# A change to a kernel

A Trainium2 kernel in raw Bass. Each change is traced through the code before it is run; then its result is given, and at the end why.

## The inputs

From the reference program:

~~~python
D_MODEL = 1024
BATCH = 1
SEQ = 256
DEPTH = 1
MIX_WIDTH = 256
CONV_K = 3
GMLP_GROUPS = 4
GMLP_CHUNK = 128
HEAD_DIM = 64
SB_HEADS = MIX_WIDTH // HEAD_DIM
FOX_HEADS = MIX_WIDTH // HEAD_DIM
Q_BLOCK = 128
N_BRANCH = 4
FFN_HIDDEN = -(-8 * D_MODEL // (3 * 256)) * 256
EPS = 1e-6
IN_SPLIT_SIZES = (MIX_WIDTH, MIX_WIDTH, MIX_WIDTH, 2 * MIX_WIDTH, MIX_WIDTH, MIX_WIDTH, MIX_WIDTH,
                  MIX_WIDTH, MIX_WIDTH, MIX_WIDTH, FOX_HEADS, N_BRANCH * D_MODEL)
N_IN = sum(IN_SPLIT_SIZES)
GRID_W = 64
CTX_LEN = 256
N_HEADS = 8
HEAD_DIM_2 = D_MODEL // 16
QK_W = N_HEADS * 2 * HEAD_DIM_2
V_W = N_HEADS * 2 * HEAD_DIM_2
ATTN_SCALE = HEAD_DIM_2 ** -0.5
ROT_FREQS = HEAD_DIM_2 // 4
ROPE_BASE = 10000.0
LAMBDA_STD = 0.1
F_GROUPS = 4
F_GROUP_DIM = D_MODEL // 8
F_W = F_GROUPS * F_GROUP_DIM
Q_OFF = 0
K_OFF = Q_OFF + QK_W
V_OFF = K_OFF + QK_W
F_OFF = V_OFF + V_W
GA_OFF = F_OFF + F_W
GF_OFF = GA_OFF + D_MODEL
PROJ_W = GF_OFF + D_MODEL
N_GROUPS = 4
def setup_inputs(seed=0):
    out = dict(first_inputs(seed))
    for name, value in second_inputs(seed + 1).items():
        if name != "x":
            out[name + "_2"] = value
    return out
def setup_inputs(seed=0):
    import zlib
    import numpy as np
    out = dict(_drawn_inputs(seed))
    spreads = {}
    factors = {'gmlp_ln_g': 5.027,
     'gmlp_ln_b': 8.0,
     'fox_q_norm_g': 7.164,
     'fox_k_norm_g': 6.886,
     'b_mod_2': 3.91,
     'norm1_g_2': 8.0,
     'norm2_g_2': 7.775,
     'lam_q1_2': 64.0,
     'lam_k1_2': 64.0,
     'lam_q2_2': 6.037,
     'lam_k2_2': 5.57,
     'subln_g_2': 8.0,
     'b_router_group_2': 8.0,
     'b_router_expert_2': 8.0,
     'final_g_2': 8.15}
    for name, (base, spread) in spreads.items():
        noise = np.random.default_rng([zlib.crc32(name.encode()), seed]).standard_normal(out[name].shape)
        drawn = base * np.exp(spread * noise) if base else spread * noise
        out[name] = __import__('jax').numpy.asarray(drawn.astype(out[name].dtype))
    for name, factor in factors.items():
        out[name] = (out[name] * factor).astype(out[name].dtype)
    return out
~~~

## The kernel

This version passes the check below. Parts that the changes do not touch are left out, as marked.

~~~python
from contextlib import ExitStack
import numpy as np
import concourse.bass as bass
from concourse import mybir
F32 = mybir.dt.float32
F32R = mybir.dt.float32r
ALU = mybir.AluOpType
ACT = mybir.ActivationFunctionType
AX = mybir.AxisListType
P = 128
D = 1024
SEQ = 256
KT = D // P
TT = SEQ // P
# ... lines 15 to 19 left out
HD = 64
HEADS2 = 8
NEXP = 16
PER_GROUP = 4
GROUPS = NEXP // PER_GROUP
WIN = 64
GROUP_SLOTS = PER_GROUP * WIN
PAIRS = NEXP // 2
# ... lines 28 to 30 left out
COL = 512
SLOT = 4 * COL
RING = 4
LATE_RING = 15
FIRST = 2
# ... lines 36 to 41 left out
def shape_tables():
    i = np.arange(P)
    parts = {}
# ... lines 45 to 73 left out
    parts["rev"] = np.tile(np.array([4.0, 3.0, 2.0, 1.0]), (P, 1))
    parts["rev16"] = np.tile(np.arange(16.0, 0.0, -1.0), (P, 1))
    parts["first_slot"] = np.tile(np.arange(NEXP) * WIN, (P, 1))
    parts["group_slot"] = np.tile(np.arange(GROUPS) * GROUP_SLOTS, (P, 1))
    parts["slots"] = np.tile(np.arange(GROUP_SLOTS), (P, 1))
    at, start = {}, 0
    for name, a in parts.items():
        at[name] = (start, a.shape[1])
        start += a.shape[1]
    return np.concatenate(list(parts.values()), 1).astype(np.float32), at
TABLES, TABLE_AT = shape_tables()
# ... lines 85 to 140 left out
def plan_units(chunks):
    pieces, units, of_chunk = [], [], []
    for c, (name, src) in enumerate(chunks):
# ... lines 144 to 149 left out
        for k0 in range(0, ks, per_piece):
            kn = min(per_piece, ks - k0)
            pieces.append(dict(chunk=c, k0=k0, ks=kn, n=n, units=[]))
            for k in range(k0, k0 + kn, per_unit):
                pieces[-1]["units"].append(len(units))
                of_chunk[c].append(len(units))
                units.append(dict(piece=len(pieces) - 1, chunk=c, k0=k, ks=min(per_unit, k0 + kn - k), n=n, maker=maker))
# ... lines 157 to 166 left out
    return pieces, units, of_chunk
def block_pair_kernel(nc, a, out):
    chunks = plan_chunks(a)
    pieces, units, units_of = plan_units(chunks)
# ... lines 171 to 177 left out
    with ctx:
        def sb(name, shape, dt=F32):
            return ctx.enter_context(nc.sbuf_tensor(name, shape, dt))
        sems = {}
        def sem(name):
            if name not in sems:
# ... lines 184 to 189 stand in the diff
        w_hi = sb("w_hi", [P, UNITS * UNIT], F32R)
        w_lo = sb("w_lo", [P, UNITS * UNIT], F32R)
# ... lines 192 to 198 stand in the diff
        qk_g = sb("qk_g", [P, 2, HD])
        junk_head = sb("junk_head", [P, P])
        bs = sb("bs", [P, 2, P])
# ... lines 202 to 208 left out
        PG = ctx.enter_context(nc.psum_tensor("gemm_ps", [P, 4, 512], F32))
        PM = ctx.enter_context(nc.psum_tensor("mix_ps", [P, 4, 512], F32))
        def at(start, *dims):
            n = int(np.prod(dims))
            v = arena[:, start:start + n]
            if len(dims) == 1:
                return v
            names = "abcd"[:len(dims)]
            return v.rearrange(f"p ({' '.join(names)}) -> p {' '.join(names)}", **dict(zip(names, dims)))
        def tab(name, *dims):
            s, n = TABLE_AT[name]
# ... lines 220 to 231 left out
        ident = tab("ident")
# ... lines 233 to 246 left out
        XN = at(11800, TT, D)
        JUNK = at(14872, D)
# ... lines 249 to 254 left out
        QT = at(0, KT, SEQ)
        KTT = at(2048, KT, 2 * SEQ)
        V2 = at(6144, 4, D)
        SG2 = at(10240, 2, TT, D)
        O = at(14336, TT, D)
# ... lines 260 to 265 left out
        CTX = at(6144, TT, D)
        JUNK_CTX, X3_ROWS = at(10248, D), at(12288, TT, D)
        JUNK2 = at(18432, D)
        MODROWS, SILU_B = at(8192, 2, COL), at(9216, KT, 32)
        SILU_E, SPREAD, MODROW = at(0, KT, 32), at(256, P), at(384, COL)
        G1 = at(1024, D)
        Y = at(2048, TT, D)
        XN3 = at(4096, TT, D)
        G2 = at(6144, D)
        JUNK3 = at(0, D)
# ... lines 276 to 279 left out
        FINAL = at(18432, D)
        wr = at(7168, KT, 20)
        JUNK4 = at(6144, D)
        IOTA = at(7328, GROUP_SLOTS)
# ... lines 284 to 295 stand in the diff
        four = acts[:, 8192:10240].rearrange("p (h k q) -> p h k q", h=2, k=4)
        def hidden_at(r):
            return acts[:, 4096 * r:4096 * (r + 1)].rearrange("p (b h k q) -> p b h k q", b=2, h=2, k=4)
        ss = st[:, 0:16]
        rs = st[:, 16:32]
        x4_sums, x4_r = st[:, 10:14], st[:, 28:30]
        gm = st[:, 32:64]
        fs = st[:, 64:160]
        ds = st[:, 160:208]
# ... lines 305 to 311 stand in the diff
            q = pieces[i]
            s = i % RING * SLOT
            return ring[:, s:s + q["ks"] * q["n"]].rearrange("p (k n) -> p k n", k=q["ks"])
        def raw_unit(u):
            unit = units[u]
            k = unit["k0"] - pieces[unit["piece"]]["k0"]
# ... lines 318 to 322 left out
        landed = [sem(f"landed{s}") for s in range(RING)]
        hi_made = sem("hi_made")
        lo_made = {"dve": sem("lo_by_vector"), "pool": sem("lo_by_gpsimd")}
        late_homes = [at(16384, SLOT), at(8192, SLOT)]
        late_homes += [late[:, SLOT * i:SLOT * (i + 1)] for i in (8, 4, 5, 0, 1, 2, 3, 6, 7)]
        late_homes += [ring[:, SLOT * i:SLOT * (i + 1)] for i in range(RING)]
        first_homes = [at(14336, SLOT), at(10240, SLOT)]
        after_attention, after_fo, after_ao, after_out2, after_all = (0, 1), (2,), (3, 4), range(5, 11), range(11, 15)
        def late_raw(f):
# ... lines 332 to 344 stand in the diff
        def down_made_wait(eng, e):
            eng.wait_ge(late_used, late_at["down", e, 1] + 1)
        def landed_wait(eng, i):
            eng.wait_ge(landed[i % RING], 16 * (i // RING + 1))
        def after(u, n=3):
# ... lines 350 to 352 left out
        def make_hi(act, u):
# ... lines 354 to 357 left out
            nc.scalar.activation(part(w_hi, u), raw_unit(u), ACT.Copy).then_inc(hi_made, 1)
        def make_lo(eng, u):
            unit = units[u]
            eng.wait_ge(hi_made, unit["split"] + 1)
            eng.tensor_tensor(part(w_lo, u), raw_unit(u), part(w_hi, u), ALU.subtract).then_inc(lo_made[unit["maker"]], 1)
# ... lines 363 to 379 left out
        def pair_wait(eng, p, bank):
            eng.wait_ge(made[p % 2], 2 * (p // 2) + 1 + bank)
        def pair_free_wait(eng, p):
            if p >= 2:
                eng.wait_ge(freed[p % 2], 2 * (p // 2))
# ... lines 385 to 389 left out
        DOWN, TURNED = PG[:, 2 * second_pair, :], PG[:, 2 * second_pair + 1, :]
# ... lines 391 to 429 left out
        def whole_chunk(half, k=KT):
# ... lines 431 to 433 left out
        def _(sp):
# ... lines 435 to 471 left out
            for i, q in enumerate(pieces):
# ... lines 473 to 479 left out
                sp.dma_start(raw(i), src).then_inc(landed[i % RING], 16)
# ... lines 481 to 488 left out
            for f in range(FIRST + LATE_RING, len(late_order)):
                sp.wait_ge(late_used, f - LATE_RING + 1)
# ... lines 491 to 505 left out
            for t in range(TT):
                sp.wait_ge(sem("out_ready"), t + 1)
                sp.dma_start(out[0, t * P:(t + 1) * P, :], XN3[:, t, :]).then_inc(sem("out_sent"), 16)
            sp.wait_ge(sem("out_sent"), 16 * TT)
        @block.gpsimd
        def _(pool):
            def load(dst, src, name, n=16):
                pool.dma_start(dst, src).then_inc(sem(name), n)
# ... lines 514 to 581 left out
        def _(pe):
# ... lines 583 to 637 left out
            nc.tensor.transpose(PM[:, 0, 0:N_ROWS], VROWS[0:N_ROWS, :], ident[0:N_ROWS, 0:N_ROWS]).then_inc(sem("consts_turned"), 1)
# ... lines 639 to 686 left out
            def weigh(w, v, o, name):
                for hd in range(HEADS1):
                    r, j = HD * (hd % 2), hd // 2
                    dst = o[r:r + HD, j * SEQ:(j + 1) * SEQ]
# ... lines 691 to 775 left out
            def modulation_cols(c):
                p = mod_step(c)
                pe.wait_ge(sem("mod_row"), c + 1)
                for m in range(4):
                    own = MODROWS[:, c % 2, m * P:(m + 1) * P] if c < 4 else MODROWS[:, c % 2, :].rearrange("q (p k) -> q k p", k=4)[:, m, :]
# ... lines 781 to 922 left out
            def mod_spread(name, c):
# ... lines 924 to 928 left out
                mm(bank(p, 1), ident[0:4, j:j + 1].to_broadcast([4, P]), BROWS[0:4, :], start=False, stop=True).then_inc(made[p % 2], 1)
# ... lines 930 to 948 left out
            def x4_turn(t, k0, k1):
                for k in range(k0, k1):
                    last = nc.tensor.transpose(turned_to("x4", k)[:, t * P:(t + 1) * P], spaced(x[:, t, :], k), ident)
# ... lines 952 to 956 left out
            def logits(k0, k1):
                for k in range(k0, k1):
                    for t in range(TT):
                        last = mm(PM[:, 0, t * 20:(t + 1) * 20], XT[:, k, t * P:(t + 1) * P], wr_scaled[:, k, :],
                                  start=(k == 0 and t == 0), stop=(k == KT - 1), skip_group_check=True)
# ... lines 962 to 984 left out
            mm(PM[:, 1, 0:NEXP], before, SELECTED[:, 0, :], start=True, stop=True)
            mm(PM[:, 1, NEXP:2 * NEXP], ones, SELECTED[:, 0, :], start=True, stop=False)
            mm(PM[:, 1, NEXP:2 * NEXP], before, SELECTED[:, 1, :], start=False, stop=True).then_inc(sem("ranks"), 1)
# ... lines 988 to 1006 stand in the diff
                    pe.wait_ge(sem("hidden_rows"), 2 * (e - 1))
                for k in range(KT):
# ... lines 1009 to 1014 left out
                    slots = XF[g % 2][:, k, j * WIN:(j + 1) * WIN]
                    gates = mm(up_bank(e)[0:WIN, :], slots, late_raw(fg)[:, k % 4, :], start=(k == 0), stop=(k == KT - 1), skip_group_check=True)
                    ups = mm(up_bank(e)[WIN:P, :], slots, late_raw(fu)[:, k % 4, :], start=(k == 0), stop=(k == KT - 1), skip_group_check=True)
                    if k % 4 == 3:
# ... lines 1019 to 1030 stand in the diff
                    last = nc.tensor.transpose(TURNED[:, j * P:(j + 1) * P], HROW[:, e % 2, j * P:(j + 1) * P], ident)
                last.then_inc(sem("hidden_turned"), 1)
# ... lines 1033 to 1040 stand in the diff
                        late_wait(pe, f)
                    h = HIDDEN[:, e % 2, k % 2, k // 2 * WIN:(k // 2 + 1) * WIN]
                    for half in range(2):
                        last = mm(DOWN[half * WIN:(half + 1) * WIN, :], h, late_raw(f)[:, k % 2, half * COL:(half + 1) * COL],
                                  start=(k == 0), stop=(k == 3), skip_group_check=True)
# ... lines 1046 to 1066 stand in the diff
                    if s == 0:
                        pair_free_wait(pe, step["mod_g2"] + 3)
# ... lines 1069 to 1081 stand in the diff
                    down_product(s - 1)
            for t in range(TT):
                scatter(PAIRS - 1, t)
# ... lines 1085 to 1090 stand in the diff
                last.then_inc(sem("rest_x_turned"), 1)
                pe.wait_ge(sem("rest_x"), 1)
                for i in range(TT * NEXP):
                    t = i // NEXP
# ... lines 1095 to 1102 left out
                    for k in range(4):
                        own = REST_HROW[:, k // 2 * SEQ:(k // 2 + 1) * SEQ].rearrange("q (p k) -> q k p", k=2)[:, k % 2, :]
                        last = nc.tensor.transpose(PG[:, 2, k * P:(k + 1) * P], own, ident)
# ... lines 1106 to 1113 left out
        def _(act):
            A = nc.scalar.activation
            chain = [0]
            def link(ins):
                chain[0] += 1
                ins.then_inc(sem("act_chain"), 1)
                act.wait_ge(sem("act_chain"), chain[0])
# ... lines 1121 to 1128 left out
            def take(p, b, out, fn=ACT.Copy, src=None, **kw):
                pair_wait(act, p, b)
                A(out, bank(p, b) if src is None else src, fn, **kw).then_inc(freed[p % 2], 1)
# ... lines 1132 to 1136 left out
            def cols(name, r, full, scale=None, shift=None):
# ... lines 1138 to 1154 left out
                else:
                    A(place[:, r, 0, 4:KT, :], full[:, 4:KT, :], ACT.Copy).then_inc(cols_act, 1)
# ... lines 1157 to 1176 left out
            A(SQ, bank(p + 2, 1), ACT.Copy).then_inc(sem("stick_qk"), 1)
# ... lines 1178 to 1181 left out
            A(SK, bank(p + 3, 0), ACT.Copy).then_inc(sem("stick_qk"), 1)
# ... lines 1183 to 1185 left out
            A(SV, bank(p + 3, 1), ACT.Copy).then_inc(sem("stick_v"), 1)
# ... lines 1187 to 1192 left out
            for t in range(TT):
                pair_wait(act, p + 5, t)
                link(A(FV[:, t, :], bank(p + 5, t)[:, 0:MIX], ACT.Copy))
                A(FR[:, t, :], bank(p + 5, t)[:, MIX:MIX + 4], ACT.Copy).then_inc(freed[(p + 5) % 2], 1)
# ... lines 1197 to 1201 left out
            def fox_T():
                act.wait_ge(sem("fox_turned"), 1)
                link(A(FT[:, 0:2, :], PM[:, 0, :], ACT.Copy))
                A(FT[:, 2:4, :], PM[:, 1, :], ACT.Copy).then_inc(sem("fox_T"), 1)
# ... lines 1206 to 1234 left out
            def mod_copy(c):
# ... lines 1236 to 1239 left out
                A(MODROWS[:, c % 2, :], bank(p, 0), ACT.Copy).then_inc(sem("mod_row"), 1)
# ... lines 1241 to 1292 left out
            for j in range(8):
# ... lines 1294 to 1299 left out
                A(RAW[:, j % 2, :, :], bank(p, j % 2), ACT.Copy).then_inc(sem("rope_raw"), 1)
# ... lines 1301 to 1309 left out
            for t in range(TT):
                pair_wait(act, p, t)
                A(FN[:, t, :], bank(p, t), ACT.Copy).then_inc(sem("four_rows"), 1)
                act.wait_ge(sem("four_rows"), t + 1)
                act.nop().then_inc(freed[p % 2], 1)
            for g in range(4):
# ... lines 1316 to 1318 left out
                A(DT[:, g % 2, :], PM[:, g % 2, :], ACT.Copy).then_inc(sem("four_A"), 1)
            N = HEADS2 * TT
            def head_rows(m):
                hd, t = m // TT, m % TT
                act.wait_ge(sem("heads_made"), m + 1)
                A(O[:, t, hd * P:(hd + 1) * P], head_slot(m), ACT.Copy).then_inc(sem("heads_rows"), 1)
# ... lines 1325 to 1328 left out
            for n in range(N):
# ... lines 1330 to 1335 left out
                for c in range(2):
                    A(PP[:, n % 2, c, :], PM[:, c, :], ACT.Exp, scale=HD ** -0.5, bias=ds[:, 16 + 2 * (n % 2) + c:17 + 2 * (n % 2) + c],
                      accum_out=ds[:, 20 + 2 * (n % 2) + c:21 + 2 * (n % 2) + c]).then_inc(sem("probs"), 1)
                if n % 4 == 3:
                    c = n // 4
                    for t in range(TT):
                        take(step["g2"] + c, t, SG2[:, c // 2, t, c % 2 * COL:(c % 2 + 1) * COL], ACT.Tanh, scale=0.5)
# ... lines 1343 to 1348 left out
            def gate_row(n):
# ... lines 1350 to 1352 left out
                A(MODROW, bank(gate_steps[n], 0), ACT.Copy).then_inc(sem("gate_row"), 1)
            gate_row(0)
            cols("heads", 0, HEADS_T, scale=lambda k: feat("subln_g_2"))
            hi_for("ao", 1)
            cols("y2", 1, Y_T, scale=lambda k: 0.5)
# ... lines 1358 to 1366 left out
                      accum_out=x4_sums[:, n:n + 1]).then_inc(sem("x4_squares"), 1)
            act.wait_ge(sem("x4_turned"), 3)
            A(XT[:, 6:8, :], PM[:, 3, :].rearrange("p (k q) -> p k q", k=2), ACT.Copy).then_inc(sem("x4_by_scalar"), 1)
# ... lines 1370 to 1376 stand in the diff
                for i in range(2):
                    k = 2 * q + i
                    A(XF[g % 2][:, k, :], gathered_to(g, q)[:, i * GROUP_SLOTS:(i + 1) * GROUP_SLOTS], ACT.Identity,
                      scale=modT[:, 3, k, 0:1], bias=modT[:, 2, k, 0:1]).then_inc(sem("xf_ready"), 1)
            gate_row(3)
            for q in range(4):
                gathered(0, q)
            act.wait_ge(sem("route_d"), 1)
            A(ms[:, 80:88], ms[:, 72:80], ACT.Exp).then_inc(sem("route_e"), 1)
            A(ms[:, 90:92], ms[:, 88:90], ACT.Exp).then_inc(sem("route_e"), 1)
            for s in range(NEXP + 1):
                if s < NEXP:
# ... lines 1389 to 1391 left out
                    A(SL[WIN:P, s % 2, :], up_bank(s)[0:WIN, :], ACT.Silu).then_inc(sem("exp_silu"), 1)
                if s < NEXP - PER_GROUP:
                    gathered(s // PER_GROUP + 1, s % PER_GROUP)
                if s >= 1:
# ... lines 1396 to 1404 stand in the diff
                for i in range(TT * NEXP):
                    act.wait_ge(sem("rest_up"), i + 1)
# ... lines 1407 to 1410 left out
        def _(dve):
            V_ = nc.vector
            chain = [0]
            def link(ins):
                chain[0] += 1
                ins.then_inc(sem("vec_chain"), 1)
                dve.wait_ge(sem("vec_chain"), chain[0])
# ... lines 1418 to 1422 left out
            def norm_rows(name, src, dst, g_turn):
                j = NORM[name]
                for t in range(TT):
                    s, r = ss[:, 2 * j + t:2 * j + t + 1], rs[:, 2 * j + t:2 * j + t + 1]
                    dve.wait_ge(squares, 2 * j + t + 1)
                    inv_sqrt(V_.tensor_scalar(r, s, 1.0 / D, EPS, ALU.mult, ALU.add))
                    ins = V_.tensor_scalar(dst[:, t, :], src[:, t, :], r, None, ALU.mult)
# ... lines 1430 to 1441 left out
            def split(dst_hi, dst_lo, src, last_sem):
                link(V_.tensor_copy(dst_hi, src))
                V_.tensor_tensor(dst_lo, src, dst_hi, ALU.subtract).then_inc(sem(last_sem), 1)
            def cols(name, r, full, scale=None, shift=None):
                j = TURN[name]
                for k in range(4):
# ... lines 1448 to 1450 left out
                    if scale is None:
# ... lines 1452 to 1463 left out
                V_.tensor_tensor(place[:, r, 1, 0:4, :], full[:, 0:4, :], place[:, r, 0, 0:4, :], ALU.subtract).then_inc(cols_dve, 1)
                dve.wait_ge(cols_act, j + 1)
                V_.tensor_tensor(place[:, r, 1, 4:KT, :], full[:, 4:KT, :], place[:, r, 0, 4:KT, :], ALU.subtract).then_inc(cols_dve, 1)
            def modulation(c):
# ... lines 1468 to 1471 left out
                dst = modT[:, part, 4 * half:4 * half + 4, :]
# ... lines 1473 to 1528 left out
            for n in range(2):
                hv = heads[:, :, n * HEADS1:(n + 1) * HEADS1, :]
                for t in range(TT):
                    ins = V_.tensor_tensor(hv[:, t], hv[:, t], qk_g[:, n, :].unsqueeze(1).to_broadcast([P, HEADS1, HD]), ALU.mult)
# ... lines 1533 to 1548 left out
            link(V_.tensor_tensor(T1, T1, tab("strict_neg").unsqueeze(1).to_broadcast([P, 4, 384]), ALU.add))
# ... lines 1550 to 1553 left out
            V_.tensor_tensor(T1, T1, PM[:, :, 0:384], ALU.subtract).then_inc(sem("stick_logw"), 1)
# ... lines 1555 to 1559 left out
            for j in range(2):
                ins = V_.tensor_tensor(y4[:, j], m4[:, j], bs[:, j, :].unsqueeze(1).to_broadcast([P, TT, P]), ALU.add)
# ... lines 1562 to 1593 left out
            for half in range(2):
                for n in range(4):
                    p = step["branch"] + 4 * half + n
                    for t in range(TT):
# ... lines 1598 to 1605 left out
                        else:
# ... lines 1607 to 1609 left out
                            ins = V_.tensor_tensor(m, m, tmp, ALU.add)
# ... lines 1611 to 1671 left out
            for j in range(8):
                dst = QT[:, 2 * j:2 * j + 2, :] if j < 4 else KTT[:, 2 * (j - 4):2 * (j - 4) + 2, SEQ:2 * SEQ]
# ... lines 1674 to 1679 left out
                V_.tensor_tensor(dst, dst, rot, ALU.add).then_inc(sem("rope_done"), 1)
# ... lines 1681 to 1686 left out
            for n in range(N):
# ... lines 1688 to 1700 left out
                V_.scalar_tensor_tensor(PP[:, n % 2, 0, :], PP[:, n % 2, 0, :], ds[:, 12:13], PP[:, n % 2, 1, :],
                                        ALU.mult, ALU.subtract).then_inc(sem("diff"), 1)
# ... lines 1703 to 1705 left out
            link(V_.tensor_copy(SPREAD, tab("mod_pick")[:, 0:1].to_broadcast([P, P])))
# ... lines 1707 to 1721 left out
            def take_gate(p, c, dst):
                pair_wait(dve, p, 1)
                V_.tensor_copy(dst[:, c * COL:(c + 1) * COL], bank(p, 1)).then_inc(freed[p % 2], 2)
# ... lines 1725 to 1727 left out
            for half in range(2):
                p = step["y"] + 3 + half
                for t in range(TT):
# ... lines 1731 to 1736 left out
                    ins = V_.tensor_tensor(ys, ys, tmp, ALU.add)
# ... lines 1738 to 1768 left out
            L = ms[:, 0:40].rearrange("p (t n) -> p t n", t=TT)
            for t in range(TT):
                ins = V_.scalar_tensor_tensor(L[:, t, :], PM[:, 0, t * 20:(t + 1) * 20], x4_r[:, t:t + 1], rb[:, :], ALU.mult, ALU.add)
# ... lines 1772 to 1774 left out
            rev16 = tab("rev16").unsqueeze(1).to_broadcast([P, TT, NEXP])
            def small(s, n):
                return ms[:, s:s + TT * n].rearrange("p (t n) -> p t n", t=TT) if n > 1 else ms[:, s:s + TT]
            def spread(v, n=4):
                return v.unsqueeze(2).to_broadcast([P, TT, n])
            def first_max(src, top, hot, tmp, order):
                n = order.shape[2]
                link(V_.tensor_reduce(top, src, AX.X, ALU.max))
                link(V_.tensor_tensor(hot, src, spread(top, n), ALU.is_equal))
                link(V_.tensor_tensor(hot, hot, order, ALU.mult))
                link(V_.tensor_reduce(tmp, hot, AX.X, ALU.max))
                link(V_.tensor_tensor(hot, hot, spread(tmp, n), ALU.is_equal))
            gmax, ghot, t1, closed = small(40, 1), small(44, 4), small(42, 1), small(52, 4)
            v1, v2, wg, den, w1, w2 = (small(60 + 2 * i, 1) for i in range(6))
            masked, rest = MASKED, ms[:, 0:32].rearrange("p (t n) -> p t n", t=TT)
            first_max(lg, gmax, ghot, t1, rev)
            link(V_.tensor_scalar(closed, ghot, 1.0, -NEG, ALU.subtract, ALU.mult))
            V_.tensor_tensor(small(72, 4), lg, spread(gmax), ALU.subtract)
            for t in range(TT):
                ins = V_.tensor_tensor(masked[:, t, :].rearrange("p (g e) -> p g e", g=GROUPS), le[:, t, :].rearrange("p (g e) -> p g e", g=GROUPS),
                                       closed[:, t, :].unsqueeze(2).to_broadcast([P, GROUPS, PER_GROUP]), ALU.add)
            link(ins)
            first_max(masked, v1, HOT[:, :, 0, :], t1, rev16)
            link(V_.scalar_tensor_tensor(rest, HOT[:, :, 0, :], NEG, masked, ALU.mult, ALU.add))
            first_max(rest, v2, HOT[:, :, 1, :], t1, rev16)
            V_.tensor_tensor(SELECTED, HOT[:, :, 0, :], HOT[:, :, 1, :], ALU.add).then_inc(sem("selected"), 1)
            V_.tensor_tensor(small(88, 1), v2, v1, ALU.subtract).then_inc(sem("route_d"), 1)
            take_gate(step["mod_g2"], 0, G2)
            code, flag = st[:, 160:164], st[:, 164:165]
            codes = st[:, 168:184].rearrange("p (g n) -> p g n", g=GROUPS)
            dve.wait_ge(sem("ranks"), 1)
            ranks = PM[:, 1, 0:2 * NEXP].rearrange("p (t e) -> p t e", t=TT)
            V_.tensor_scalar(OVER, ranks, WIN, -4096.0, ALU.is_ge, ALU.mult)
            link(V_.tensor_tensor(SLOT_OF, ranks, tab("first_slot").unsqueeze(1).to_broadcast([P, TT, NEXP]), ALU.add))
            link(V_.tensor_tensor(SLOT_OF, SLOT_OF, OVER, ALU.add))
            for t in range(TT):
                ins = V_.tensor_tensor(CHOICE[:, t], HOT[:, t], SLOT_OF[:, t, :].unsqueeze(1).to_broadcast([P, 2, NEXP]), ALU.mult)
            link(ins)
            link(V_.tensor_reduce(code, CHOICE.rearrange("p t c e -> p (t c) e"), AX.X, ALU.add))
            link(V_.tensor_tensor(codes, code.unsqueeze(1).to_broadcast([P, GROUPS, 4]),
                                  tab("group_slot").unsqueeze(2).to_broadcast([P, GROUPS, 4]), ALU.subtract))
# ... lines 1816 to 1841 stand in the diff
            link(V_.tensor_scalar(flag, flag, WIN, None, ALU.is_gt))
            V_.tensor_copy(crowded[0:1, 0:1], flag[0:1, :]).then_inc(sem("crowded_ready"), 1)
            take_gate(step["mod_g2"] + 1, 1, G2)
            pick_rows(1)
            dve.wait_ge(sem("route_e"), 2)
            link(V_.tensor_reduce(wg, small(80, 4), AX.X, ALU.add))
            r = small(90, 1)
            link(V_.tensor_scalar(den, r, 1.0, None, ALU.add))
# ... lines 1850 to 1860 stand in the diff
                    for half in range(2):
                        if s >= 2:
                            dve.wait_ge(sem("hidden_turned"), s - 1)
                        own = slice(half * SEQ, (half + 1) * SEQ)
                        V_.tensor_tensor(HROW[half * WIN:(half + 1) * WIN, s % 2, :].rearrange("q (j p) -> q j p", j=2),
                                         SL[WIN:P, s % 2, own].rearrange("q (p k) -> q k p", k=2),
                                         up_bank(s)[WIN:P, own].rearrange("q (p k) -> q k p", k=2), ALU.mult).then_inc(sem("hidden_rows"), 1)
                if s >= 1:
                    e = s - 1
# ... lines 1870 to 1881 stand in the diff
            again = dve.value_load(crowded[0:1, 0:1], min_val=0, max_val=1)
            with dve.If(again == 1):
                rest_links = [0]
                def rest_link(ins):
# ... lines 1886 to 1895 stand in the diff
                for k in range(KT):
                    ins = V_.tensor_scalar(REST_T[:, k, :], PG[:, k // 2, k % 2 * SEQ:(k % 2 + 1) * SEQ], modT[:, 3, k, 0:1], modT[:, 2, k, 0:1],
                                           ALU.mult, ALU.add)
                ins.then_inc(sem("rest_x"), 1)
                for i in range(TT * NEXP):
                    t, e = i // NEXP, i % NEXP
# ... lines 1902 to 1906 left out
                    gate = late_gates[:, t, e:e + 1]
                    for half in range(2):
# ... lines 1909 to 1911 left out
                        else:
                            ins = V_.scalar_tensor_tensor(acc, PG[:, half, :], gate, acc, ALU.mult, ALU.add)
                        if half == 0:
                            rest_link(ins)
                    ins.then_inc(sem("rest_added"), 1)
                    dve.wait_ge(sem("rest_added"), i + 1)
                    if e == NEXP - 1:
                        rest_link(V_.tensor_tensor(REST_ACC, REST_ACC, G2, ALU.mult))
                        rest_link(V_.tensor_tensor(x[:, t, :], x[:, t, :], REST_ACC, ALU.add))
            for t in range(TT):
                dve.wait_ge(sem("scattered"), 2 * PAIRS - 1 + t)
                link(V_.tensor_tensor(XN3[:, t, :], PM[:, 2 * t:2 * t + 2, :].rearrange("p b n -> p (b n)"), G2, ALU.mult))
                V_.tensor_tensor(x[:, t, :], x[:, t, :], XN3[:, t, :], ALU.add).then_inc(sem("x_4"), 1)
            dve.wait_ge(sem("late_in"), 96)
            j = NORM["last"]
            for t in range(TT):
                sq, r = ss[:, 2 * j + t:2 * j + t + 1], rs[:, 2 * j + t:2 * j + t + 1]
                dve.wait_ge(squares, 2 * j + t + 1)
                inv_sqrt(V_.tensor_scalar(r, sq, 1.0 / D, EPS, ALU.mult, ALU.add))
                V_.scalar_tensor_tensor(XN3[:, t, :], x[:, t, :], r, FINAL, ALU.mult, ALU.mult).then_inc(sem("out_ready"), 1)
# ... lines 1932 to 1949 left out
~~~

## The check

Each version is built for the chip and then run in the instruction-level simulator with its race detector on. The run must end, and the outputs must be finite and agree with the reference within bounds. A version can fail by a data race, a semaphore race, a deadlock, NaN or inf, wrong values, a read of memory that it has not written, or a refusal by the build. The simulator fills memory that was never written with NaN and refuses most reads of bytes that still belong to an earlier tile.

## Change 1, to the kernel above

~~~diff
--- before.py
+++ after.py
@@ -184,6 +184,7 @@
                 sems[name] = ctx.enter_context(nc.semaphore(name))
             return sems[name]
         ring = sb("ring", [P, RING * SLOT])
+        tables_base = nc.sbuf_base
         tables = sb("tables_sb", [P, RESIDENT])
         x = sb("x_sb", [P, TT, D])
         late_base = nc.sbuf_base
@@ -192,7 +193,13 @@
         acts = sb("acts", [P, 10240], F32R)
         late = nc.alloc_sbuf_tensor_at("late_ring", [P, 9 * SLOT], F32, offset=late_base)
         assert nc.sbuf_base >= late_base + 4 * 9 * SLOT
+        arena_base = nc.sbuf_base
         arena = sb("arena", [P, 19456])
+        arena_r = nc.alloc_sbuf_tensor_at("arena_rounded", [P, 6144], F32R, offset=arena_base)
+        ys_r = nc.alloc_sbuf_tensor_at("ys_rounded", [P, SLOT], F32R, offset=arena_base + 4 * 14336)
+        spent = TABLE_AT["strict_neg"][0]
+        assert spent + TT * D <= TABLE_AT["mod_pick"][0]
+        x_low = nc.alloc_sbuf_tensor_at("x_low", [P, TT, D], F32R, offset=tables_base + 4 * spent)
         feat_cols = sb("feat_cols", [P, N_ROWS])
         late_feats = sb("late_feats", [P, 3, KT])
         lnw = sb("lnw", [P, 2, MIX])
@@ -284,12 +291,13 @@
         SL = at(1024, 2, HID)
         HROW = at(7584, 2, 2 * P)
         HIDDEN = at(0, 2, 2, P)
-        PICK = at(2048, 2, TT, GROUP_SLOTS)
-        PICK_T = at(3072, 2, SEQ)
-        PICK_G = at(3584, TT, P)
-        GATED = at(3840, TT, P)
+        PICK = arena_r[:, 2048:3584].rearrange("p (b t n) -> p b t n", b=3, t=TT)
+        PICK_F = at(2048, 3, TT, GROUP_SLOTS)
+        PICK_T = arena_r[:, 3584:3584 + SEQ]
+        SLOT_GATES = at(3840, NEXP)
+        XH = arena_r[:, 4096:6144].rearrange("p (t d) -> p t d", t=TT)
         XF = (at(12288, KT, GROUP_SLOTS), at(10240, KT, GROUP_SLOTS))
-        YS = at(14336, 2, 2, COL)
+        YS = ys_r[:, :].rearrange("p (h n c) -> p h n c", h=2, n=2)
         REST_HROW, REST_HIDDEN, REST_ACC = at(1536, HID), at(2048, 4, P), at(10240, D)
         REST_T = at(12288, KT, SEQ)
         place = acts[:, 0:8192].rearrange("p (r h k q) -> p r h k q", r=2, h=2, k=KT)
@@ -305,7 +313,7 @@
         ms = st[:, 208:416]
         SELECTED = st[:, 32:64].rearrange("p (t e) -> p t e", t=TT)
         SLOT_OF, OVER = (st[:, 64 + 32 * i:96 + 32 * i].rearrange("p (t e) -> p t e", t=TT) for i in range(2))
-        MASKED = ms[:, 92:124].rearrange("p (t e) -> p t e", t=TT)
+        GATES = MASKED = ms[:, 92:124].rearrange("p (t e) -> p t e", t=TT)
         HOT = ms[:, 124:188].rearrange("p (t c e) -> p t c e", t=TT, c=2)
         CHOICE = at(896, 64).rearrange("p (t c e) -> p t c e", t=TT, c=2)
         def raw(i):
@@ -332,13 +340,16 @@
             v = first_homes[f] if f < FIRST else late_homes[(f - FIRST) % LATE_RING]
             k = 2 if late_order[f][0] == "down" else 4
             return v.rearrange("p (k n) -> p k n", k=k)
-        late_landed = [sem(f"late_landed{slot}") for slot in range(LATE_RING)]
+        in_ring = [len([i for i in range(len(pieces)) if i % RING == r]) for r in range(RING)]
+        late_landed = [sem(f"late_landed{slot}") for slot in range(LATE_RING - RING)] + landed
+        landed_earlier = [0] * (LATE_RING - RING) + in_ring
         first_landed = [sem(f"first_landed{slot}") for slot in range(FIRST)]
         def late_wait(eng, f):
             if f < FIRST:
                 eng.wait_ge(first_landed[f], 16)
             else:
-                eng.wait_ge(late_landed[(f - FIRST) % LATE_RING], 16 * ((f - FIRST) // LATE_RING + 1))
+                slot = (f - FIRST) % LATE_RING
+                eng.wait_ge(late_landed[slot], 16 * (landed_earlier[slot] + (f - FIRST) // LATE_RING + 1))
         late_used = sem("late_used")
         def up_made_wait(eng, e):
             eng.wait_ge(late_used, late_at["up", e, 1] + 1)
@@ -988,19 +999,17 @@
             mm(PM[:, 2, 0:NEXP], ones, SELECTED[:, 0, :], start=True, stop=False)
             mm(PM[:, 2, 0:NEXP], ones, SELECTED[:, 1, :], start=False, stop=True).then_inc(sem("totals"), 1)
             mod_rows("mod_g2", 1, KT // 2, KT)
-            def gather(g, q):
+            def gather(g, q, parts=(XH, x_low)):
                 pe.wait_ge(sem("picked"), g + 1)
-                if (g, q) == (0, 0):
-                    pe.wait_ge(sem("x4_rows"), 2)
-                if (g, q) == (0, 2):
-                    pe.wait_ge(sem("totals_read"), 1)
                 dst = gathered_to(g, q)
-                for i in range(2):
-                    k = 2 * q + i
-                    for t in range(TT):
-                        last = mm(dst[:, i * GROUP_SLOTS:(i + 1) * GROUP_SLOTS], XN3[:, t, k * P:(k + 1) * P], PICK[:, g % 2, t, :],
-                                  start=(t == 0), stop=(t == TT - 1))
-                last.then_inc(sem("gathered"), 1)
+                for v in parts:
+                    for i in range(2):
+                        k = 2 * q + i
+                        for t in range(TT):
+                            last = mm(dst[:, i * GROUP_SLOTS:(i + 1) * GROUP_SLOTS], v[:, t, k * P:(k + 1) * P], PICK[:, g % 3, t, :],
+                                      start=(v is XH and i == 0 and t == 0), stop=(v is x_low and t == TT - 1), skip_group_check=True)
+                if parts[-1] is x_low:
+                    last.then_inc(sem("gathered"), 1)
             def gate_and_up(e):
                 g, j = e // PER_GROUP, e % PER_GROUP
                 if e >= 2:
@@ -1019,12 +1028,22 @@
                         gates.then_inc(late_used, 1)
                         ups.then_inc(late_used, 1)
             def pick_turn(p):
-                pe.wait_ge(sem("picked_gates"), p + 1)
                 for t in range(TT):
-                    last = nc.tensor.transpose(TURNED[:, t * P:(t + 1) * P], PICK_G[:, t, :], ident)
+                    last = nc.tensor.transpose(TURNED[:, t * P:(t + 1) * P], PICK_F[:, p // 2 % 3, t, p % 2 * P:(p % 2 + 1) * P], ident)
                 last.then_inc(sem("pick_turned"), 1)
+            def slot_gates(g):
+                pe.wait_ge(sem("picked"), g + 1)
+                pe.wait_ge(sem("gates"), TT)
+                for pair in range(2):
+                    e = PER_GROUP * g + 2 * pair
+                    for t in range(TT):
+                        last = mm(TURNED[:, SEQ + e:SEQ + e + 2], PICK_F[:, g % 3, t, pair * P:(pair + 1) * P], GATES[:, t, e:e + 2],
+                                  start=(t == 0), stop=(t == TT - 1), skip_group_check=True)
+                last.then_inc(sem("slot_gates"), 1)
             def hidden_turn(e):
                 pe.wait_ge(sem("hidden_rows"), 2 * (e + 1))
+                if e == 0:
+                    pe.wait_ge(sem("slot_gates_taken"), 1)
                 if e % 2 == 1:
                     pe.wait_ge(sem("pick_T"), e // 2 + 1)
                 for j in range(2):
@@ -1033,8 +1052,7 @@
             def down_product(e):
                 pe.wait_ge(sem("hidden_T"), e + 1)
                 if e >= 1:
-                    pe.wait_ge(sem("y_by_scalar"), e)
-                    pe.wait_ge(sem("y_by_vector"), e)
+                    pe.wait_ge(sem("y_low"), 2 * e)
                 for k in range(4):
                     f = late_at["down", e, k // 2]
                     if k % 2 == 0:
@@ -1046,21 +1064,29 @@
                     if k % 2 == 1:
                         last.then_inc(late_used, 1)
             def scatter(p, t):
-                pe.wait_ge(sem("y_by_scalar"), 2 * p + 2)
-                pe.wait_ge(sem("y_by_vector"), 2 * p + 2)
+                pe.wait_ge(sem("y_low"), 4 * p + 4)
                 pe.wait_ge(sem("pick_T"), p + 1)
                 for half in range(2):
-                    last = mm(PM[:, 2 * t + half, :], PICK_T[:, p % 2, t * P:(t + 1) * P], YS[:, p % 2, half, :],
-                              start=(p == 0), stop=(p == PAIRS - 1), skip_group_check=True)
+                    for part_ in range(2):
+                        last = mm(PM[:, 2 * t + half, :], PICK_T[:, t * P:(t + 1) * P], YS[:, part_, half, :],
+                                  start=(p == 0 and part_ == 0), stop=(p == PAIRS - 1 and part_ == 1), skip_group_check=True)
                 last.then_inc(sem("scattered"), 1)
+            pe.wait_ge(sem("x4_rows"), 2)
             for q in range(4):
-                gather(0, q)
+                if q == 2:
+                    pe.wait_ge(sem("totals_read"), 1)
+                gather(0, q, (XH,))
             mod_spread("mod_g2", 1)
+            for q in range(4):
+                pe.wait_ge(sem("x_low"), 2 * (q // 2 + 1))
+                gather(0, q, (x_low,))
             for s in range(NEXP + 1):
                 if s < 2:
                     pair_free_wait(pe, step["mod_g2"] + 2 + s)
                 if s < NEXP:
                     gate_and_up(s)
+                if s < NEXP and s % PER_GROUP == 0:
+                    slot_gates(s // PER_GROUP)
                 if s >= 2 and s % 2 == 0:
                     pick_turn(s // 2 - 1)
                 if s < NEXP - PER_GROUP:
@@ -1069,13 +1095,13 @@
                     if s >= 1:
                         pe.wait_ge(sem("xf_ready"), 2 * (4 + s))
                     if s >= 2:
-                        pe.wait_ge(sem("y_by_scalar"), s - 1)
-                        pe.wait_ge(sem("y_by_vector"), s - 1)
+                        pe.wait_ge(sem("y_low"), 2 * (s - 1))
                     gather(s // PER_GROUP + 1, s % PER_GROUP)
                 if s >= 1:
                     hidden_turn(s - 1)
-                if s >= 3:
-                    scatter((s - 3) // 2, (s + 1) % 2)
+                if s >= 3 and s % 2 == 1:
+                    for t in range(TT):
+                        scatter((s - 3) // 2, t)
                 if s >= 1:
                     if s < NEXP - PER_GROUP:
                         pe.wait_ge(sem("xf_ready"), 2 * (4 + s + 1))
@@ -1085,6 +1111,7 @@
             pe.wait_ge(sem("crowded_ready"), 1)
             again = pe.value_load(crowded[0:1, 0:1], min_val=0, max_val=1)
             with pe.If(again == 1):
+                pe.wait_ge(sem("rest_rows"), 1)
                 for k in range(KT):
                     for t in range(TT):
                         last = nc.tensor.transpose(PG[:, k // 2, k % 2 * SEQ + t * P:k % 2 * SEQ + (t + 1) * P], XN3[:, t, k * P:(k + 1) * P], ident)
@@ -1370,7 +1397,7 @@
             gate_row(2)
             act.wait_ge(sem("root_ready"), x4_root)
             for t in range(TT):
-                A(XN3[:, t, :].rearrange("q (h k p) -> q h k p", h=2, k=4), x[:, t, :].rearrange("q (h p k) -> q h k p", h=2, k=4), ACT.Copy, scale=x4_r[:, t:t + 1]).then_inc(sem("x4_rows"), 1)
+                A(XH[:, t, :].rearrange("q (h k p) -> q h k p", h=2, k=4), x[:, t, :].rearrange("q (h p k) -> q h k p", h=2, k=4), ACT.Copy, scale=x4_r[:, t:t + 1]).then_inc(sem("x4_rows"), 1)
             def gathered(g, q):
                 n = 4 * g + q
                 act.wait_ge(sem("gathered"), n + 1)
@@ -1396,9 +1423,12 @@
                     e = s - 1
                     p, r = e // 2, e % 2 * WIN
                     down_made_wait(act, e)
-                    if p >= 2:
-                        act.wait_ge(sem("scattered"), 2 * (p - 1))
-                    A(YS[r:r + WIN, p % 2, 0, :], DOWN[0:WIN, :], ACT.Copy).then_inc(sem("y_by_scalar"), 1)
+                    if p >= 1:
+                        act.wait_ge(sem("scattered"), 2 * p)
+                    act.wait_ge(sem("slot_gates_taken"), e // PER_GROUP + 1)
+                    for half in range(2):
+                        b = slice(half * WIN, (half + 1) * WIN)
+                        A(YS[r:r + WIN, 0, half, :], DOWN[b, :], ACT.Copy, scale=SLOT_GATES[r:r + WIN, e:e + 1]).then_inc(sem("y_high"), 1)
             act.wait_ge(sem("crowded_ready"), 1)
             again = act.value_load(crowded[0:1, 0:1], min_val=0, max_val=1)
             with act.If(again == 1):
@@ -1816,26 +1846,23 @@
             def pick_rows(g):
                 if g == 0:
                     dve.wait_ge(sem("late_in"), 96)
-                if g >= 2:
-                    dve.wait_ge(sem("gathered"), 4 * (g - 1))
+                if g >= 3:
+                    dve.wait_ge(sem("gathered"), 4 * (g - 2))
+                    dve.wait_ge(sem("pick_turned"), 2 * (g - 2))
                 for t in range(TT):
-                    ins = V_.tensor_scalar(PICK[:, g % 2, t, :], IOTA, codes[:, g, 2 * t:2 * t + 1], None, ALU.is_equal)
+                    ins = V_.tensor_scalar(PICK[:, g % 3, t, :], IOTA, codes[:, g, 2 * t:2 * t + 1], None, ALU.is_equal)
                 link(ins)
                 for t in range(TT):
-                    ins = V_.scalar_tensor_tensor(PICK[:, g % 2, t, :], IOTA, codes[:, g, 2 * t + 1:2 * t + 2], PICK[:, g % 2, t, :],
+                    ins = V_.scalar_tensor_tensor(PICK[:, g % 3, t, :], IOTA, codes[:, g, 2 * t + 1:2 * t + 2], PICK[:, g % 3, t, :],
                                                   ALU.is_equal, ALU.add)
                 ins.then_inc(sem("picked"), 1)
-            def pick_gates(p):
-                g, window = p // 2, IOTA[:, p % 2 * P:(p % 2 + 1) * P]
-                if p >= 1:
-                    dve.wait_ge(sem("pick_turned"), p)
+            pick_rows(0)
+            dve.wait_ge(sem("x4_rows"), 2)
+            for half in range(2):
+                own = slice(half * COL, (half + 1) * COL)
                 for t in range(TT):
-                    V_.tensor_scalar(GATED[:, t, :], window, codes[:, g, 2 * t:2 * t + 1], w1[:, t:t + 1], ALU.is_equal, ALU.mult)
-                for t in range(TT):
-                    ins = V_.tensor_scalar(PICK_G[:, t, :], window, codes[:, g, 2 * t + 1:2 * t + 2], w2[:, t:t + 1], ALU.is_equal, ALU.mult)
-                link(ins)
-                V_.tensor_tensor(PICK_G, PICK_G, GATED, ALU.add).then_inc(sem("picked_gates"), 1)
-            pick_rows(0)
+                    V_.scalar_tensor_tensor(x_low[:, t, own].rearrange("q (k p) -> q k p", k=4), x[:, t, own].rearrange("q (p k) -> q k p", k=4),
+                                            x4_r[:, t:t + 1], XH[:, t, own].rearrange("q (k p) -> q k p", k=4), ALU.mult, ALU.subtract).then_inc(sem("x_low"), 1)
             dve.wait_ge(sem("totals"), 1)
             V_.tensor_reduce(flag, PM[:, 2, 0:NEXP], AX.X, ALU.max).then_inc(sem("totals_read"), 1)
             dve.wait_ge(sem("totals_read"), 1)
@@ -1850,11 +1877,19 @@
             link(V_.tensor_tensor(den, den, wg, ALU.mult))
             link(V_.reciprocal(w1, den))
             link(V_.tensor_tensor(w2, w1, r, ALU.mult))
+            for t in range(TT):
+                link(V_.tensor_scalar(GATES[:, t, :], HOT[:, t, 0, :], w1[:, t:t + 1], None, ALU.mult))
+                V_.scalar_tensor_tensor(GATES[:, t, :], HOT[:, t, 1, :], w2[:, t:t + 1], GATES[:, t, :], ALU.mult, ALU.add).then_inc(sem("gates"), 1)
             for s in range(NEXP + 1):
+                if s < NEXP and s % PER_GROUP == 0:
+                    dve.wait_ge(sem("slot_gates"), s // PER_GROUP + 1)
+                    V_.tensor_copy(SLOT_GATES[:, s:s + PER_GROUP], TURNED[:, SEQ + s:SEQ + s + PER_GROUP]).then_inc(sem("slot_gates_taken"), 1)
                 if s >= 2 and s % 2 == 0:
                     p = s // 2 - 1
                     dve.wait_ge(sem("pick_turned"), p + 1)
-                    V_.tensor_copy(PICK_T[:, p % 2, :], TURNED[:, 0:SEQ]).then_inc(sem("pick_T"), 1)
+                    if p >= 1:
+                        dve.wait_ge(sem("scattered"), 2 * p)
+                    V_.tensor_copy(PICK_T, TURNED[:, 0:SEQ]).then_inc(sem("pick_T"), 1)
                 if s < NEXP:
                     dve.wait_ge(sem("exp_silu"), s + 1)
                     up_made_wait(dve, s)
@@ -1870,12 +1905,10 @@
                     p, rows_ = e // 2, slice(e % 2 * WIN, (e % 2 + 1) * WIN)
                     dve.wait_ge(sem("hidden_turned"), e + 1)
                     V_.tensor_copy(HIDDEN[:, e % 2].rearrange("p j q -> p (j q)"), TURNED[:, 0:2 * P]).then_inc(sem("hidden_T"), 1)
-                    down_made_wait(dve, e)
-                    if p >= 2:
-                        dve.wait_ge(sem("scattered"), 2 * (p - 1))
-                    V_.tensor_copy(YS[rows_, p % 2, 1, :], DOWN[WIN:P, :]).then_inc(sem("y_by_vector"), 1)
-                if s % 2 == 1:
-                    pick_gates(s // 2)
+                    for half in range(2):
+                        dve.wait_ge(sem("y_high"), 2 * e + half + 1)
+                        V_.scalar_tensor_tensor(YS[rows_, 1, half, :], DOWN[half * WIN:(half + 1) * WIN, :], SLOT_GATES[rows_, e:e + 1],
+                                                YS[rows_, 0, half, :], ALU.mult, ALU.subtract).then_inc(sem("y_low"), 1)
                 if s in (2, 6):
                     pick_rows(s // PER_GROUP + 2)
             dve.wait_ge(sem("crowded_ready"), 1)
@@ -1886,10 +1919,10 @@
                     rest_links[0] += 1
                     ins.then_inc(sem("rest_chain"), 1)
                     dve.wait_ge(sem("rest_chain"), rest_links[0])
-                late_gates = MASKED
+                late_gates = GATES
                 for t in range(TT):
-                    rest_link(V_.tensor_scalar(late_gates[:, t, :], HOT[:, t, 0, :], w1[:, t:t + 1], None, ALU.mult))
-                    rest_link(V_.scalar_tensor_tensor(late_gates[:, t, :], HOT[:, t, 1, :], w2[:, t:t + 1], late_gates[:, t, :], ALU.mult, ALU.add))
+                    ins = V_.tensor_tensor(XN3[:, t, :], XH[:, t, :], x_low[:, t, :], ALU.add)
+                ins.then_inc(sem("rest_rows"), 1)
                 rest_link(V_.tensor_scalar(OVER, SLOT_OF, 0.0, None, ALU.is_lt))
                 rest_link(V_.tensor_tensor(late_gates, late_gates, OVER, ALU.mult))
                 dve.wait_ge(sem("rest_x_turned"), 1)
~~~

### Trace

1. Hunks in order.
- Aliases: `arena_r`, `ys_r` and `x_low` (2048 columns over the tables from `strict_neg`) are F32R views.
- Views: `PICK` gets 3 slots (2048:3584), `PICK_T` one (3584:3840), `SLOT_GATES` 3840:3856, `XH` 4096:6144, `YS` splits into high and low parts.
- `GATES` shares `MASKED`. Late slots 11 to 14 reuse `landed`.
- PE: `gather` in two parts, new `slot_gates` into `TURNED`, `pick_turn` loses its wait, `hidden_turn(0)` gains one, `down_product` and `scatter` wait on `y_low`, and `scatter` runs both t on odd s.
- ACT: writes `XH`, and scales both halves of `DOWN` into `YS`.
- DVE: `pick_rows` mod 3, `x_low`, `GATES`, a copy to `SLOT_GATES`, `y_low`, and the rest branch rebuilds `XN3`.

2. Aliases. `XH` covers the bytes of `XN3` (4096..6143). `XN3` is next written in the rest branch or at the end. The end write waits for `scattered` >= 15, and PE issues that scatter after every gather. The rest write is an elementwise in-place add of the same layout, signalled by `rest_rows`. `YS` is 14336..16383, where it stood before. `PICK` ends at 3583 and `PICK_T` at 3839. `SLOT_GATES` starts at 3840, clear of both. `x_low` is bounded by the assert; the table order is left out, so which tables lie beneath it cannot be read here.

3. F32R operands. `PICK`, `XH`, `x_low`, `YS` and `PICK_T` are each written under an F32R name by ACT or DVE. Transposes and gate products use `PICK_F` in F32 beside F32 `ident` and `GATES`. The dtypes pair up.

4. Late semaphores. `late_homes` is 2 + 9 + 4 = 15 long, so index 11 + r is ring r. The wait becomes 16 * (`in_ring[r]` + 1) on the first trip. The lines issuing the DMAs into those slots are partly left out, but the count fits one continuing semaphore per ring slot.

5. First gather. XH pass: q = 0 starts at i = 0, t = 0, clearing the bank's bits. At i = 1 the columns have clear bits and are overwritten, then t = 1 adds. The x_low pass uses start=False and adds. DVE increments `x_low` in the order half 0 t 0, half 0 t 1, then half 1. PE wants 2 for q = 0, 1 (k = 0..3) and 4 for q = 2, 3. Before q = 2, PE wants `totals_read`. DVE reaches it after `x4_rows`, which ACT gives without needing a gather. No cycle forms.

6. `pick_rows`. g = 2 takes slot 2, unused so far. g = 3 takes slot 0, after `gathered` >= 4 and `pick_turned` >= 2. `slot_gates(0)` read slot 0 ahead of `pick_turn(1)` on PE, and matmuls complete in program order. That reuse is ordered.

7. Gate values. For the pair e, e+1, `TURNED[:, SEQ + e:SEQ + e + 2]` is 128 slots by 2 columns. Expert e uses rows `r:r + WIN` and column e, which is its own window. Start at t = 0 clears the bank's bits; t = 1 then adds to the two columns just set. Pair 1's clear comes after pair 0 is complete, and data is kept. The values are right.

8. Could `slot_gates(0)` overwrite the bank still holding the last `mod_g2` row? It waits for `gates` >= 2. DVE makes those after `take_gate(step["mod_g2"] + 1, 1, G2)`, with many linked operations between. Ordered.

9. `YS` and `PICK_T`. ACT for e = 2 wants `scattered` >= 2; PE at s = 3 runs scatter(0,0) and (0,1) before `down_product(2)`. Their `y_low` >= 4 comes from e = 0, 1. DVE at s = 4 wants `scattered` >= 2, already given, and writes `PICK_T`; `hidden_turn(3)` wants `pick_T` >= 2. Last: scatter(7) wants `y_low` 32, which is 16 * 2. No deadlock.

10. `DOWN` bank. ACT reads half 0, increments `y_high`, then reads half 1 while DVE reads half 0. Those are partitions 64..127 and 0..63, different quadrants, which the Trainium skill's PSUM page allows. DVE half 1 waits for `y_high` 2e + 2. The next writer waits for `y_low`.

11. `TURNED` bank, s = 0. DVE copies `TURNED[:, SEQ + s:...]` after `slot_gates` >= 1. PE's next writer of the bank is `hidden_turn(0)` at s = 1, which has `pe.wait_ge(sem("slot_gates_taken"), 1)`. This trip is closed by that line.

12. `TURNED` bank, s = 4. Before it, `down_product(2)` at s = 3 waited for `hidden_T` >= 3, so earlier reads are over when `slot_gates(1)` writes. Then `last.then_inc(sem("slot_gates"), 1)` brings the count to 2. DVE passes `dve.wait_ge(sem("slot_gates"), s // PER_GROUP + 1)` and reads columns 260..263 on all 128 partitions. What does PE do next? s = 4 is even, so `pick_turn(1)` follows at once. Its first line was `pe.wait_ge(sem("picked_gates"), p + 1)`, and the diff removes it with nothing in its place. It transposes into `TURNED[:, t * P:(t + 1) * P]`, columns 0..255 of the same bank, all four quadrants.

13. Does anything else order that pair? `hidden_turn(3)` waits for `pick_T` >= 2, which implies the gate copy, but it stands after `pick_turn(1)`. The wait on `slot_gates_taken` exists only for e == 0. DVE waits for `pick_turned` only after its gate copy. So DVE's read and PE's transposes are released by the same event, with no edge between them. The columns are disjoint, but the Trainium skill's PSUM page says that a TensorE write and a VectorE read in one bank and quadrant collide even at disjoint columns. The same happens at s = 8 and s = 12.

14. Remaining: in the rest branch `late_gates = GATES` is complete before use, and `rest_rows` is waited for by PE before transposing `XN3`. The ACT scale starts at r while its PSUM input starts at b; the Trainium skill does not state a rule against it, and the scale shares the output's partitions.

15. Weighing: arithmetic, counts and slot reuse hold. The unordered PE write and DVE read of the `TURNED` bank at s = 4 are present on every run. The forecast is a PSUM bank conflict there. The remaining doubt is whether disjoint columns of one bank are reported.

Verdict before the run: it fails with a data race (chance of passing: 32 in 100).

### Result

The version read memory that it had not written, or went out of bounds.

~~~text
RuntimeError: Attempt to read data for sbuf tensor arena (id: 13) accessed memory that's potentially conflicting with
  - arena_rounded_50 (line 198, 
~~~

## Trying a fix

The message refuses a read through `arena` of bytes last written through `arena_rounded`, allocated at line 198; the rest is cut. Change 1 writes `PICK`, columns 2048 to 3583, under `arena_r`, then reads them as `PICK_F`, a view of `arena`. `slot_gates(0)` would be the first such read. This repair reads the picks under the name that wrote them and pairs them with F32R operands. A rounded identity replaces the F32 transpose with an exact product of zeros and ones. `split` gives the gates a high and a low part. Columns 3856 to 4047 are free between `SLOT_GATES` and `XH`, and both new tables fit there. Separately, steps 12 and 13 show the `TURNED` bank unordered, so `slot_gates` also waits for its copy.

~~~diff
--- before.py
+++ after.py
@@ -293,5 +293,6 @@
         HIDDEN = at(0, 2, 2, P)
         PICK = arena_r[:, 2048:3584].rearrange("p (b t n) -> p b t n", b=3, t=TT)
-        PICK_F = at(2048, 3, TT, GROUP_SLOTS)
+        IDENT_R = arena_r[:, 3856:3984]
+        GATE_PARTS = arena_r[:, 3984:4048].rearrange("p (t h e) -> p t h e", t=TT, h=2)
         PICK_T = arena_r[:, 3584:3584 + SEQ]
         SLOT_GATES = at(3840, NEXP)
@@ -1030,5 +1031,6 @@
             def pick_turn(p):
                 for t in range(TT):
-                    last = nc.tensor.transpose(TURNED[:, t * P:(t + 1) * P], PICK_F[:, p // 2 % 3, t, p % 2 * P:(p % 2 + 1) * P], ident)
+                    last = mm(TURNED[:, t * P:(t + 1) * P], PICK[:, p // 2 % 3, t, p % 2 * P:(p % 2 + 1) * P], IDENT_R,
+                              start=True, stop=True, skip_group_check=True)
                 last.then_inc(sem("pick_turned"), 1)
             def slot_gates(g):
@@ -1038,7 +1040,9 @@
                     e = PER_GROUP * g + 2 * pair
                     for t in range(TT):
-                        last = mm(TURNED[:, SEQ + e:SEQ + e + 2], PICK_F[:, g % 3, t, pair * P:(pair + 1) * P], GATES[:, t, e:e + 2],
-                                  start=(t == 0), stop=(t == TT - 1), skip_group_check=True)
+                        for part_ in range(2):
+                            last = mm(TURNED[:, SEQ + e:SEQ + e + 2], PICK[:, g % 3, t, pair * P:(pair + 1) * P], GATE_PARTS[:, t, part_, e:e + 2],
+                                      start=(t == 0 and part_ == 0), stop=(t == TT - 1 and part_ == 1), skip_group_check=True)
                 last.then_inc(sem("slot_gates"), 1)
+                pe.wait_ge(sem("slot_gates_taken"), g + 1)
             def hidden_turn(e):
                 pe.wait_ge(sem("hidden_rows"), 2 * (e + 1))
@@ -1857,4 +1861,5 @@
                                                   ALU.is_equal, ALU.add)
                 ins.then_inc(sem("picked"), 1)
+            link(V_.tensor_copy(IDENT_R, ident))
             pick_rows(0)
             dve.wait_ge(sem("x4_rows"), 2)
@@ -1880,5 +1885,6 @@
             for t in range(TT):
                 link(V_.tensor_scalar(GATES[:, t, :], HOT[:, t, 0, :], w1[:, t:t + 1], None, ALU.mult))
-                V_.scalar_tensor_tensor(GATES[:, t, :], HOT[:, t, 1, :], w2[:, t:t + 1], GATES[:, t, :], ALU.mult, ALU.add).then_inc(sem("gates"), 1)
+                link(V_.scalar_tensor_tensor(GATES[:, t, :], HOT[:, t, 1, :], w2[:, t:t + 1], GATES[:, t, :], ALU.mult, ALU.add))
+                split(GATE_PARTS[:, t, 0, :], GATE_PARTS[:, t, 1, :], GATES[:, t, :], "gates")
             for s in range(NEXP + 1):
                 if s < NEXP and s % PER_GROUP == 0:
~~~

Every printed read of the picks now goes through `arena_r`. The identity is complete before `picked`, and `gates` still reaches 2. Vector copies each group's gates before it needs any later Tensor work, so the added wait closes no cycle. The risks are the small F32R products of two columns, the left-out `mm` helper, and another aliased or unordered access hidden behind the first refusal. These weigh moderately against a local repair. Chance of passing: 66 in 100.

The patched version passed the check.

The run confirms that with the picks read through `arena_r` no refusal remains and values stay within bounds; the patched version was not run on a chip. No run tested the added wait alone. It orders the `TURNED` pair, but for g below 3 it also holds `gather(g + 1, 0)` until Vector's copy is done. The lines of `gathered_to` are left out; the `y_low` wait before that gather suggests that it writes the `DOWN` bank and did not need this order. It makes the `e == 0` wait in `hidden_turn` redundant. The columns called free rest partly on left-out lines.

## Why change 1 failed

The rule comes from the check's own text, which refuses most reads of bytes that still belong to an earlier tile. Here the picks belonged to `arena_rounded`, which last wrote them, and neither the equal address nor the wait on `picked` made a read through `arena` acceptable. Before the change `PICK` and `PICK_G` were both `at` views, so writer and reader shared one owner. For this fault only the checker objects; the bytes read on a chip would be the same.

The trace in hindsight. Step 3 tested dtypes and stopped short: "The dtypes pair up." It never asked under which tensor the bytes were written and read. Step 2 compared address ranges and the order of accesses, but not the owner, and missed the same point. With the stated refusal of bytes that belong to an earlier tile, the printed views gave the result before the run.

Steps 12 and 13 still stand by the code: in the failing version nothing orders the Vector copy at s = 4 against `pick_turn(1)`. No run shows that collision, since the refused read at s = 0 likely comes first. The patched version does not have it, because PE waits for `slot_gates_taken` at the end of each `slot_gates`. Step 15 ranked this later fault first, so the verdict had the failure right and its kind wrong.

To carry over. When a change lays a second tensor over existing bytes to get another dtype, check for each read that it goes through the tensor that wrote the bytes; for most reads, matching addresses, dtypes and semaphores do not satisfy this simulator.
